# A change to a kernel

A Trainium2 kernel in Tile. Each change is traced through the code before it is run; then its result is given, and at the end why.

## The inputs

From the reference program:

~~~python
D_MODEL = 1024
BATCH = 1
SEQ = 256
DEPTH = 2
CONV_DIM = 512
CONV_WIDTH = 3
RET_HEADS = 4
RET_HEAD_DIM = 128
RET_DIM = RET_HEADS * RET_HEAD_DIM
GLA_HEADS = 4
GLA_KEY_HEAD_DIM = 64
GLA_VAL_HEAD_DIM = 128
GLA_KEY_DIM = GLA_HEADS * GLA_KEY_HEAD_DIM
GLA_VAL_DIM = GLA_HEADS * GLA_VAL_HEAD_DIM
GLA_GATE_RANK = 16
GLA_GATE_TAU = 16.0
N_BRANCHES = 3
CHUNK = 64
D_FF = (((8 * D_MODEL + 2) // 3 + 255) // 256) * 256
ROPE_BASE = 10000.0
EPS = 1e-6
IN_COLS = 3 * CONV_DIM + 4 * RET_DIM + 2 * GLA_KEY_DIM + 2 * GLA_VAL_DIM + GLA_GATE_RANK + N_BRANCHES * D_MODEL
kernel_name = "hybrid_conv_retention_gla_gated_block"
_drawn_inputs = setup_inputs
def setup_inputs(seed: int = 0) -> dict:
    key = jax.random.key(seed)
    ks = jax.random.split(key, 20)
    f32 = jnp.float32
    def normal(k, shape, scale):
        return jax.random.normal(k, shape, f32) * scale
    def gain(k, shape):
        return 1.0 + 0.1 * jax.random.normal(k, shape, f32)
    return {
        "x": normal(ks[0], (BATCH, SEQ, D_MODEL), 1.0),
        "positions": jnp.broadcast_to(jnp.arange(SEQ, dtype=jnp.int32), (BATCH, SEQ)),
        "norm_mix_pre": gain(ks[1], (DEPTH, D_MODEL)),
        "w_in": normal(ks[2], (DEPTH, D_MODEL, IN_COLS), D_MODEL ** -0.5),
        "conv_w": normal(ks[3], (DEPTH, CONV_WIDTH, CONV_DIM), CONV_WIDTH ** -0.5),
        "ret_gn_w": gain(ks[4], (DEPTH, RET_DIM)),
        "gla_w_a2": normal(ks[5], (DEPTH, GLA_GATE_RANK, GLA_KEY_DIM), GLA_GATE_RANK ** -0.5),
        "gla_b_a": normal(ks[6], (DEPTH, GLA_KEY_DIM), 0.1),
        "gla_gn_w": gain(ks[7], (DEPTH, GLA_VAL_DIM)),
        "w_branch_a": normal(ks[8], (DEPTH, CONV_DIM, D_MODEL), CONV_DIM ** -0.5),
        "w_branch_b": normal(ks[9], (DEPTH, RET_DIM, D_MODEL), RET_DIM ** -0.5),
        "w_branch_c": normal(ks[10], (DEPTH, GLA_VAL_DIM, D_MODEL), GLA_VAL_DIM ** -0.5),
        "w_out": normal(ks[11], (DEPTH, D_MODEL, D_MODEL), D_MODEL ** -0.5),
        "norm_mix_post": gain(ks[12], (DEPTH, D_MODEL)),
        "norm_ffn_pre": gain(ks[13], (DEPTH, D_MODEL)),
        "w_ffn_gate": normal(ks[14], (DEPTH, D_MODEL, D_FF), D_MODEL ** -0.5),
        "w_ffn_up": normal(ks[15], (DEPTH, D_MODEL, D_FF), D_MODEL ** -0.5),
        "w_ffn_down": normal(ks[16], (DEPTH, D_FF, D_MODEL), D_FF ** -0.5),
        "norm_ffn_post": gain(ks[17], (DEPTH, D_MODEL)),
    }
def setup_inputs(seed=0):
    import zlib
    import numpy as np
    out = dict(_drawn_inputs(seed))
    spreads = {}
    factors = {}
    for name, (base, spread) in spreads.items():
        noise = np.random.default_rng([zlib.crc32(name.encode()), seed]).standard_normal(out[name].shape)
        drawn = base * np.exp(spread * noise) if base else spread * noise
        out[name] = __import__('jax').numpy.asarray(drawn.astype(out[name].dtype))
    for name, factor in factors.items():
        out[name] = (out[name] * factor).astype(out[name].dtype)
    return out
~~~

## The kernel

This version passes the check below. Lines that stand in the diff are not repeated here, as marked.

~~~python
from contextlib import ExitStack
import numpy as np
import concourse.bass as bass
import concourse.tile as tile
from concourse import mybir
from concourse._compat import with_exitstack
F32 = mybir.dt.float32
F32R = mybir.dt.float32r
I32 = mybir.dt.int32
U8 = mybir.dt.uint8
AF = mybir.ActivationFunctionType
ALU = mybir.AluOpType
PSUM = bass.MemoryType.PSUM
P = 128
D = 1024
SEQ = 256
NT = SEQ // P
DEPTH = 2
# ... lines 19 to 28 stand in the diff
    1065353216, 1063104471, 1061157137, 1059470816, 1058010522, 1056527311, 1054337179, 1052440602,
    1050798235, 1049376004, 1047712804, 1045579757, 1043732615, 1042133056, 1040747895, 1038909397,
    1036831949, 1035032952, 1033475086, 1032126029, 1030116803, 1028093503, 1026341397, 1024824136,
    1023510242, 1021334738, 1019364176, 1017657739, 1016180025, 1014779187, 1012562929, 1010643729,
    1008981770, 1007542573, 1005959600, 1003801108, 1001931932, 1000313292, 998911607, 997151245,
    995049015, 993228559, 991652109, 990286959, 988353832, 986306396, 984533390, 982998030,
    981668463, 979567074, 977573004, 975846211, 974350870, 973033389, 970790694, 968848599,
    967166815, 965710450, 964208660, 962024421, 960132947, 958494999, 957076594, 955395299]
TWO_PI = [6.25, 0.03271484375, 0.000469207763671875, 1.2516975402832031e-06, 3.958120942115784e-09,
          9.094947017729282e-12, 1.1510792319313623e-12]
C_ID, C_DD, C_DO, C_IF, C_M, C_LM, C_END = 0, 128, 640, 1152, 1216, 2368, 3264
def shape_constants():
    i = np.arange(P)
    diff = (i[None, :] - i[:, None]).astype(np.float64)
    c = np.zeros((P, C_END), np.float32)
    c[:, C_ID:C_DD] = np.eye(P)
    for h in range(HEADS):
        g = 1.0 - 2.0 ** (-5.0 - h)
        c[:, C_DD + h * P:C_DD + (h + 1) * P] = np.where(diff >= 0, P ** -0.5 * g ** np.maximum(diff, 0), 0.0)
        c[:, C_DO + h * P:C_DO + (h + 1) * P] = P ** -0.5 * g ** (P + diff)
    c[:, C_IF:C_M] = np.array(INV_FREQ_BITS, np.uint32).view(np.float32)[None, :]
    m = np.zeros((9, P, P))
    tp, t = i[:, None], i[None, :]
    m[0] = tp > t
    for l in range(7):
        b = 1 << l
        mid = (t // (2 * b)) * 2 * b + b
        m[1 + l] = np.where(t >= mid, (tp >= mid) & (tp <= t), (tp > t) & (tp < mid))
    m[8] = tp <= t
    c[:, C_M:C_LM] = (m / 16.0).transpose(1, 0, 2).reshape(P, 9 * P)
    for l in range(7):
        b = 1 << l
        same = (tp // (2 * b)) == (t // (2 * b))
        c[:, C_LM + l * P:C_LM + (l + 1) * P] = same & (tp % (2 * b) < b) & (t % (2 * b) >= b)
    return c
# ... lines 64 to 98 stand in the diff
        for _ in range(n):
            self.issue()
@with_exitstack
def trunk(ctx: ExitStack, tc: tile.TileContext, ins, out):
    nc = tc.nc
    V, A, G, T = nc.vector, nc.scalar, nc.gpsimd, nc.tensor
    const = ctx.enter_context(tc.tile_pool(name="const", bufs=1))
    raw_pool = ctx.enter_context(tc.tile_pool(name="rawp", bufs=NRAW))
    wpool = ctx.enter_context(tc.tile_pool(name="wp", bufs=NSLOT))
    p1 = ctx.enter_context(tc.tile_pool(name="p1", bufs=1))
    sm = ctx.enter_context(tc.tile_pool(name="sm", bufs=4))
    ps = ctx.enter_context(tc.tile_pool(name="ps", bufs=1, space=PSUM))
    cnt = [0]
# ... lines 112 to 153 stand in the diff
                W.add(ins["w_ffn_down"][l], f * 512, n // P, nb * 512, 512)
# ... lines 155 to 172 stand in the diff
    G.memset(mhalf, -0.5)
    gaT = []
    for t in range(NT):
        g = const.tile([17, P], F32, tag=f"gaT{t}", name=f"gaT{t}")
        G.memset(g, 1.0)
        gaT.append(g)
    def rsqrt(v, n=1):
        G.tensor_tensor(v, v, mhalf[:, :n], ALU.pow)
    def mm3(acc, lhs, k, whi, wlo, kw, first, last):
        hi, lo = lhs
# ... lines 183 to 192 stand in the diff
            T.transpose(tp[:, c * P:(c + 1) * P], src[:, c * P:(c + 1) * P], ident)
        ho = hi[:, c0:c0 + n, :].rearrange("p k n -> p (k n)")
        lo_ = lo[:, c0:c0 + n, :].rearrange("p k n -> p (k n)")
        A.copy(ho, tp[:, :n * P])
        V.tensor_tensor(lo_, tp[:, :n * P], ho.bitcast(F32), ALU.subtract)
    def pair(kt, tag, bufs):
        return (p1.tile([P, kt, P], F32R, tag=tag + "hi", name=nm(tag + "hi"), bufs=bufs),
# ... lines 200 to 228 stand in the diff
            return gt(n)
        posf = sm.tile([P, NT], F32, tag="posf", name="posf")
        V.tensor_copy(posf, posi)
        r = tt()
        for t in range(NT):
            V.tensor_scalar(r[:, t * 64:(t + 1) * 64], cst[:, C_IF:C_M], posf[:, t:t + 1], None, ALU.mult)
        def rounded(src, mult, magic):
            o = tt()
            V.tensor_scalar(o, src, mult, None, ALU.mult)
            V.tensor_scalar(o, o, magic, None, ALU.add)
            V.tensor_scalar(o, o, magic, None, ALU.subtract)
            return o
        m0 = 12582912.0
        q = {}
        inv = float(np.float32(1.0 / (2.0 * np.pi)))
        full = rounded(r, inv, 2 * m0)
        q["h"] = rounded(full, 1.0, 4096 * m0)
        q["l"] = tt()
        V.tensor_tensor(q["l"], full, q["h"], ALU.subtract)
        for s in "h0 h1 h2 l0 h3 l1 Rm m0 m1 l2 m2 h4 l3 m3 h5 l4 h6 Rk k0 k1 k2 k3".split():
            if s[0] == "R":
                q[s[1]] = rounded(r, inv, m0)
            else:
                V.scalar_tensor_tensor(r, q[s[0]], -TWO_PI[int(s[1])], r, ALU.mult, ALU.add)
        lim = 3.1415925
        V.tensor_scalar(r, r, lim, -lim, ALU.min, ALU.max)
        c = tt()
        A.activation(c, r, AF.Abs)
        V.tensor_scalar(c, c, -1.0, float(np.float32(np.pi / 2)), ALU.mult, ALU.add)
        cos = const.tile([P, NT, 64], F32, tag="cos", name="cos")
        sin = const.tile([P, NT, 2, 64], F32, tag="sin", name="sin")
        A.activation(cos.rearrange("p t n -> p (t n)"), c, AF.Sin)
        A.activation(sin[:, :, 1, :], r.rearrange("p (t n) -> p t n", t=NT), AF.Sin)
        V.tensor_scalar(sin[:, :, 0, :], sin[:, :, 1, :], -1.0, None, ALU.mult)
# ... lines 263 to 318 stand in the diff
            o = gt(512, "qkT", 6)
# ... lines 320 to 333 stand in the diff
            A.copy(ghi, e)
            V.tensor_tensor(glo, e, ghi.bitcast(F32), ALU.subtract)
            gl.append((ghi, glo))
# ... lines 337 to 347 stand in the diff
                                    sin[:, t, s].unsqueeze(1).to_broadcast([P, 4, 64]), ALU.mult)
                G.tensor_tensor(a, a, b, ALU.add)
                tp = bank("tp")
                for c in range(4):
                    T.transpose(tp[:, c * P:(c + 1) * P], a[:, c * P:(c + 1) * P], ident)
                o = gt(512, "qkT", 6)
                A.copy(o, tp)
                outs.append(h4(o))
            return outs
        rqT = rotary_T(block())
        rkT = rotary_T(block())
        S_gla = {}
        cross = {}
        def par(S, o):
            return S.rearrange("p (a b n) -> p a b n", a=2, b=2)[:, :, o, :]
        def scores(S, jobs):
            accs = [bank("ac") for _ in range(2)]
            for i, (kq, _) in enumerate(jobs):
                for a in range(2):
                    for o in range(2):
                        r = slice(64 * o, 64 * o + 64)
                        c = (2 * i + a) * P
                        T.matmul(accs[o][:, c:c + P], kq[0][a][r], kq[1][a][r], start=True, stop=True)
            for i, (_, m) in enumerate(jobs):
                for o in range(2):
                    src = accs[o][:, i * 256:(i + 1) * 256].rearrange("p (a n) -> p a n", a=2)
                    if m == "diag":
                        V.tensor_tensor(par(S, o), src, ident.unsqueeze(1).to_broadcast([P, 2, P]), ALU.mult)
                    elif m == "all":
                        A.copy(par(S, o), src)
                    else:
                        V.copy_predicated(par(S, o), lmask[:, m - 1, :].unsqueeze(1).to_broadcast([P, 2, P]), src)
        for t in TS:
# ... lines 381 to 387 stand in the diff
                    acc = bank("ac")
                    rhs = mlev[:, m0:m0 + 4, :].rearrange("p l n -> p (l n)")
                    T.matmul(acc, gl[t][0][:, pr * P:(pr + 1) * P], rhs, start=True, stop=False)
                    T.matmul(acc, gl[t][1][:, pr * P:(pr + 1) * P], rhs, start=False, stop=True)
                    f = gt()
                    A.activation(f, acc, AF.Exp)
                    a = gt()
                    V.tensor_tensor(h4(a), h4(f), qkT[t][:, pr, :].unsqueeze(1).to_broadcast([P, 4, P]), ALU.mult)
                    V.tensor_tensor(h4(f), h4(f), qkT[t][:, 2 + pr, :].unsqueeze(1).to_broadcast([P, 4, P]),
                                    ALU.mult)
                    qf.append(h4(a))
                    kf.append(h4(f))
                for i in range(4):
# ... lines 401 to 407 stand in the diff
                    else:
                        jobs.append((([kf[a][:, i, :] for a in range(2)], [qf[a][:, i, :] for a in range(2)]), m))
                while jobs:
                    scores(S, jobs[:2])
                    jobs = jobs[2:]
        S_gla[(0, 1)] = gt(512, "S", 3)
        scores(S_gla[(0, 1)], [((cross[0], cross[8]), "all")])
        def drain(accs):
# ... lines 416 to 422 stand in the diff
            outs = []
            for t in TS:
                acc = bank("ac")
                for h in range(4):
                    for j in range(t + 1):
                        T.matmul(acc[:, h * P:(h + 1) * P], h4(S[(j, t)])[:, h, :], v[j][:, h, :],
# ... lines 429 to 456 stand in the diff
            for h in range(4):
                T.matmul(acc[:, h * P:(h + 1) * P], rkT[j][:, h, :], rqT[t][:, h, :], start=True, stop=True)
            S = gt(512, "S", 3)
            c = C_DD if j == t else C_DO
            V.tensor_tensor(S, acc, cst[:, c:c + 512], ALU.mult)
            S_ret[(j, t)] = S
# ... lines 463 to 471 stand in the diff
            mv = sm.tile([P, 4, 2], F32, tag="mv", name=nm("mv"))
            for h in range(4):
                V.bn_stats(st[:, h, :], o_ret[t][:, h * P:(h + 1) * P])
                V.bn_aggr(mv[:, h, :], st[:, h, :])
            rs = sm.tile([P, 4], F32, tag="rs4", name=nm("rs4"))
            G.tensor_scalar(rs, mv[:, :, 1], EPS, None, ALU.add)
            rsqrt(rs, 4)
            y = gt()
            for h in range(4):
# ... lines 481 to 493 stand in the diff
            A.copy(zT[:, :, 2 + t * P:2 + (t + 1) * P], h4(tp))
# ... lines 495 to 502 stand in the diff
            y = gt()
            for c in range(4):
                yc = y[:, c * P:(c + 1) * P]
                V.tensor_scalar(yc, zT[:, c, t * P:t * P + P], cw[:, c, 0:1], None, ALU.mult)
                for i in (1, 2):
                    V.scalar_tensor_tensor(yc, zT[:, c, t * P + i:t * P + i + P], cw[:, c, i:i + 1], yc,
                                           ALU.mult, ALU.add)
            V.tensor_tensor(y, y, tp, ALU.mult)
            yT = pair(4, "yT", 4)
            hi = yT[0].rearrange("p k n -> p (k n)")
            A.copy(hi, y)
            V.tensor_tensor(yT[1].rearrange("p k n -> p (k n)"), y, hi.bitcast(F32), ALU.subtract)
            yT_a.append(yT)
        merged = [gt(XW, "xs", 2)[:, :D] for _ in TS]
        mT = [None, None]
        for br in range(3):
            if br == 0:
                yT = yT_a
            else:
                yT = []
                for t in TS:
                    yT.append(pair(4, "yT", 4))
                    to_T((y_b, y_c)[br - 1][t], yT[t][0], yT[t][1], 0)
            sig = {}
# ... lines 527 to 534 stand in the diff
                c = slice(nb * 512, (nb + 1) * 512)
                s = sig[(nb, t)]
                if br == 0:
                    V.tensor_tensor(merged[t][:, c], s, acc, ALU.mult)
                else:
                    V.tensor_tensor(s, s, acc, ALU.mult)
                    (G if br == 1 else V).tensor_tensor(merged[t][:, c], merged[t][:, c], s, ALU.add)
# ... lines 542 to 597 stand in the diff
                gs = block(n)
                ups = block(n)
                for t in TS:
                    aT[(f, t)] = act(t, gs[t], ups[t], n)
            if f == 0:
                continue
            if f == 1:
                acc_d = [[bank("ac") for _ in range(2)] for _ in TS]
            if f < 5:
# ... lines 607 to 628 stand in the diff
def kernel(**inputs):
    import concourse.bacc as _bacc
    from concourse.bass_utils import run_bass_kernel_spmd as _run
    nc = _bacc.Bacc("TRN2", target_bir_lowering=False, num_devices=1)
    arrays, args = {}, {}
    named = [(n, np.ascontiguousarray(inputs[n])) for n in _INS] + [("consts", shape_constants())]
    for name, a in named:
# ... lines 636 to 642 stand in the diff
~~~

## The check

Each version is built for the chip and then run in the instruction-level simulator with its race detector on. The run must end, and the outputs must be finite and agree with the reference within bounds. A version can fail by a data race, a semaphore race, a deadlock, NaN or inf, wrong values, a read of memory that it has not written, or a refusal by the build. The simulator fills memory that was never written with NaN and refuses most reads of bytes that still belong to an earlier tile. Tile gives a tile its slot at its first write; tiles of one tag take their slots in the order in which the code first writes them, while other ready work may be reordered; a deadlock over slots is found when the kernel is built.

## Change 1, to the kernel above

~~~diff
--- before.py
+++ after.py
@@ -19,10 +19,12 @@
 HEADS = 4
 D_FF = 2816
 EPS = 1e-6
-UW = 2112
+UW = 1024
 XW = 4 * (SEQ + 2)
-NSLOT = 4
-NRAW = 2
+NSLOT = 8
+NRAW = 4
+W_AHEAD = 300
+URGENT = 600
 OFF = dict(cu=0, cb=512, cc=1024, rq=1536, rk=2048, rv=2560, rg=3072, gqk=3584,
            gv=4096, gr=4608, gate_a=5136, gate_b=6160, gate_c=7184)
 INV_FREQ_BITS = [
@@ -64,35 +66,36 @@
 class Weights:
     def __init__(self, tc, raw_pool, pool):
         self.tc, self.nc, self.raw_pool, self.pool = tc, tc.nc, raw_pool, pool
-        self.units, self.live, self.issued, self.next = [], {}, 0, 0
+        self.base = tc.cur_priority
+        self.units, self.blocks, self.live, self.issued, self.next = [], [], {}, 0, 0
     def add(self, ap2d, r0, nk, c0, n):
-        assert nk * n <= UW
-        self.units.append((ap2d, r0, nk, c0, n))
+        step = UW // n
+        us = []
+        for k in range(0, nk, step):
+            us.append((len(self.units), k))
+            self.units.append((ap2d, r0 + k * P, min(step, nk - k), c0, n))
+        self.blocks.append(us)
     def issue(self):
         if self.issued == len(self.units):
             return
         u = self.issued
         w, r0, nk, c0, n = self.units[u]
         nc = self.nc
-        with self.tc.high_priority():
+        with self.tc.high_priority(offset=min(W_AHEAD, max(self.tc.cur_priority - self.base, 0))):
             raw = self.raw_pool.tile([P, UW], F32, tag="raw", name=f"raw{u}")
-            rv = raw[:, :nk * n]
-            nc.sync.dma_start(out=rv.rearrange("p (k n) -> p k n", n=n),
-                              in_=w[r0:r0 + nk * P, c0:c0 + n].rearrange("(k p) n -> p k n", p=P))
             hi = self.pool.tile([P, UW], F32R, tag="whi", name=f"whi{u}")
             lo = self.pool.tile([P, UW], F32R, tag="wlo", name=f"wlo{u}")
-            nc.scalar.copy(hi[:, :nk * n], rv)
-            nc.vector.tensor_tensor(lo[:, :nk * n], rv, hi[:, :nk * n].bitcast(F32), ALU.subtract)
-        self.live[u] = (hi[:, :nk * n].rearrange("p (k n) -> p k n", n=n),
-                        lo[:, :nk * n].rearrange("p (k n) -> p k n", n=n), nk)
+            c = slice(0, nk * n)
+            nc.sync.dma_start(out=raw[:, c].rearrange("p (k n) -> p k n", n=n),
+                              in_=w[r0:r0 + nk * P, c0:c0 + n].rearrange("(k p) n -> p k n", p=P))
+            nc.scalar.copy(hi[:, c], raw[:, c])
+            nc.vector.tensor_tensor(lo[:, c], raw[:, c], hi[:, c].bitcast(F32), ALU.subtract)
+        self.live[u] = (hi[:, c].rearrange("p (k n) -> p k n", n=n), lo[:, c].rearrange("p (k n) -> p k n", n=n), nk)
         self.issued += 1
-    def start(self):
-        for _ in range(NSLOT):
-            self.issue()
     def take(self):
-        u = self.next
+        us = self.blocks[self.next]
         self.next += 1
-        return u
+        return us
     def get(self, u):
         return self.live[u]
     def done(self, n=1):
@@ -112,42 +115,46 @@
     def nm(s):
         cnt[0] += 1
         return f"{s}_{cnt[0]}"
-    def gt(cols=512, tag="gt", bufs=7, dt=F32):
+    def gt(cols=512, tag="gt", bufs=5, dt=F32):
         return p1.tile([P, cols], dt, tag=tag, name=nm(tag), bufs=bufs)
+    def ut():
+        return gt(512, "ut", 4)
     def bank(tag):
         return ps.tile([P, 512], F32, tag=tag, name=nm(tag), bufs={"mm": 3, "tp": 1, "ac": 4}[tag])
     def h4(ap):
         return ap.rearrange("p (h n) -> p h n", h=4)
     x_sb = [const.tile([P, D], F32, tag=f"x{t}", name=f"x{t}") for t in range(NT)]
-    for t in range(NT):
-        nc.sync.dma_start(out=x_sb[t], in_=ins["x"][0, t * P:(t + 1) * P, :])
     cst = const.tile([P, C_M], F32, tag="cst", name="cst")
-    A.dma_start(out=cst, in_=ins["consts"][:, :C_M])
+    W = Weights(tc, raw_pool, wpool)
     ident = cst[:, C_ID:C_DD]
+    with tc.high_priority():
+        nc.sync.dma_start(out=x_sb[0], in_=ins["x"][0, 0:P, :])
+        nc.sync.dma_start(out=ident, in_=ins["consts"][:, C_ID:C_DD])
     posi = const.tile([P, NT], I32, tag="posi", name="posi")
-    A.dma_start(out=posi, in_=ins["positions"][0].rearrange("(t p) -> p t", p=P))
     def norm_w(name, l):
         w = p1.tile([P, D], F32, tag="nw", name=nm("nw"), bufs=2)
         nc.sync.dma_start(out=w, in_=ins[name][l].partition_broadcast(P))
         return w
-    w_mix_pre = norm_w("norm_mix_pre", 0)
-    W = Weights(tc, raw_pool, wpool)
+    with tc.high_priority():
+        w_mix_pre = norm_w("norm_mix_pre", 0)
+    def load_rest():
+        nc.sync.dma_start(out=x_sb[1], in_=ins["x"][0, P:2 * P, :])
+        nc.sync.dma_start(out=posi, in_=ins["positions"][0].rearrange("(t p) -> p t", p=P))
+        nc.sync.dma_start(out=cst[:, C_DD:], in_=ins["consts"][:, C_DD:C_M])
     for l in range(DEPTH):
         w_in = ins["w_in"][l]
-        W.add(w_in, 0, 8, OFF["gr"], 264)
-        W.add(w_in, 0, 8, OFF["gr"] + 264, 264)
-        for nme in ("gqk", "rq", "rk", "gv", "rv", "rg", "cc", "cu", "cb"):
-            for half in range(2):
-                W.add(w_in, half * 512, 4, OFF[nme], 512)
+        W.add(w_in, 0, 8, OFF["gqk"], 512)
+        W.add(w_in, 0, 8, OFF["gr"], 256)
+        W.add(w_in, 0, 8, OFF["gr"] + 256, 272)
+        for nme in ("rq", "rk", "rv", "rg", "gv", "cc", "cu", "cb"):
+            W.add(w_in, 0, 8, OFF[nme], 512)
         for br in "abc":
             for nb in range(2):
-                for half in range(2):
-                    W.add(w_in, half * 512, 4, OFF["gate_" + br] + nb * 512, 512)
+                W.add(w_in, 0, 8, OFF["gate_" + br] + nb * 512, 512)
             for nb in range(2):
                 W.add(ins["w_branch_" + br][l], 0, 4, nb * 512, 512)
         for nb in range(2):
-            for half in range(2):
-                W.add(ins["w_out"][l], half * 512, 4, nb * 512, 512)
+            W.add(ins["w_out"][l], 0, 8, nb * 512, 512)
         def down(f):
             n = min(512, D_FF - f * 512)
             for nb in range(2):
@@ -155,18 +162,25 @@
         for f in range(6):
             n = min(512, D_FF - f * 512)
             for wn in ("w_ffn_gate", "w_ffn_up"):
-                for half in range(2):
-                    W.add(ins[wn][l], half * 512, 4, f * 512, n)
+                W.add(ins[wn][l], 0, 8, f * 512, n)
             if 1 <= f:
                 down(f - 1)
         down(5)
-    W.start()
-    mraw = raw_pool.tile([P, UW], F32, tag="raw", name="mraw")
-    A.dma_start(out=mraw[:, :C_END - C_M], in_=ins["consts"][:, C_M:])
+    for u in range(NSLOT):
+        W.issue()
+        if u == 1:
+            load_rest()
     mlev = const.tile([P, 9, P], F32R, tag="mlev", name="mlev")
-    G.tensor_copy(mlev.rearrange("p l n -> p (l n)"), mraw[:, :9 * P])
     lmask = const.tile([P, 7, P], U8, tag="lmask", name="lmask")
-    G.tensor_copy(lmask.rearrange("p l n -> p (l n)"), mraw[:, 9 * P:C_END - C_M])
+    mflat, lflat = mlev.rearrange("p l n -> p (l n)"), lmask.rearrange("p l n -> p (l n)")
+    for i in range(2):
+        mraw = raw_pool.tile([P, UW], F32, tag="raw", name=f"mraw{i}")
+        nc.sync.dma_start(out=mraw, in_=ins["consts"][:, C_M + i * UW:C_M + (i + 1) * UW])
+        if i == 0:
+            G.tensor_copy(mflat[:, :UW], mraw)
+        else:
+            G.tensor_copy(mflat[:, UW:], mraw[:, :9 * P - UW])
+            G.tensor_copy(lflat, mraw[:, 9 * P - UW:])
     one = const.tile([P, 1], F32, tag="one", name="one")
     G.memset(one, 1.0)
     mhalf = const.tile([P, 4], F32, tag="mhalf", name="mhalf")
@@ -183,10 +197,14 @@
         T.matmul(acc, hi[:, k, :], whi[:, kw, :], start=first, stop=False)
         T.matmul(acc, hi[:, k, :], wlo[:, kw, :], start=False, stop=False)
         T.matmul(acc, lo[:, k, :], whi[:, kw, :], start=False, stop=last)
-    def run_unit(acc, lhs, u, k0, ktot):
-        whi, wlo, nk = W.get(u)
-        for k in range(nk):
-            mm3(acc, lhs, k0 + k, whi, wlo, k, k0 + k == 0, k0 + k == ktot - 1)
+    def run(acc, lhs, us, first=True, last=True, done=False):
+        for i, (u, k0) in enumerate(us):
+            whi, wlo, nk = W.get(u)
+            for k in range(nk):
+                mm3(acc, lhs, k0 + k, whi, wlo, k, first and k0 + k == 0,
+                    last and i == len(us) - 1 and k == nk - 1)
+            if done:
+                W.done()
     def to_T(src, hi, lo, c0, n=4):
         tp = bank("tp")
         for c in range(n):
@@ -200,29 +218,36 @@
                 p1.tile([P, kt, P], F32R, tag=tag + "lo", name=nm(tag + "lo"), bufs=bufs))
     def pre_norm(t, w):
         xs = gt(XW, "xs", 2)[:, :D]
+        hT = pair(8, f"hT{t}", 1)
+        for c in range(2):
+            cs = slice(c * 512, (c + 1) * 512)
+            V.tensor_tensor(xs[:, cs], x_sb[t][:, cs], w[:, cs], ALU.mult)
+            to_T(xs[:, cs], hT[0], hT[1], 4 * c)
         ss = sm.tile([P, 1], F32, tag="ss", name=nm("ss"))
-        A.activation(xs, x_sb[t], AF.Square, scale=1.0 / 32.0, accum_out=ss)
         rs = sm.tile([P, 1], F32, tag="rs", name=nm("rs"))
+        junk = gt(XW, "xs", 2)[:, :D]
+        A.activation(junk, x_sb[t], AF.Square, scale=1.0 / 32.0, accum_out=ss)
         G.tensor_scalar(rs, ss, EPS, None, ALU.add)
         rsqrt(rs)
-        V.scalar_tensor_tensor(xs, x_sb[t], rs, w, ALU.mult, ALU.mult)
-        hT = pair(8, f"hT{t}", 1)
-        for c in range(2):
-            to_T(xs[:, c * 512:(c + 1) * 512], hT[0], hT[1], 4 * c)
-        return hT
-    def post_norm(t, banks, w):
+        return hT, rs
+    def post_norm(t, banks, w, after=None):
         ss = sm.tile([P, 2], F32, tag="ss2", name=nm("ss2"))
+        rs = sm.tile([P, 1], F32, tag="rs", name=nm("rs"))
+        tmp = []
         for nb in range(2):
+            c = slice(nb * 512, (nb + 1) * 512)
+            o = ut()
+            V.tensor_tensor(o, banks[nb], w[:, c], ALU.mult)
+            tmp.append(o)
             junk = gt()
             A.activation(junk, banks[nb], AF.Square, scale=1.0 / 32.0, accum_out=ss[:, nb:nb + 1])
-        rs = sm.tile([P, 1], F32, tag="rs", name=nm("rs"))
         G.tensor_scalar(rs, ss[:, 0:1], ss[:, 1:2], EPS, ALU.add, ALU.add)
         rsqrt(rs)
         for nb in range(2):
             c = slice(nb * 512, (nb + 1) * 512)
-            tmp = gt()
-            V.scalar_tensor_tensor(tmp, banks[nb], rs, w[:, c], ALU.mult, ALU.mult)
-            V.tensor_tensor(x_sb[t][:, c], x_sb[t][:, c], tmp, ALU.add)
+            V.scalar_tensor_tensor(x_sb[t][:, c], tmp[nb], rs, x_sb[t][:, c], ALU.mult, ALU.add)
+            if after:
+                after(c)
     def trig():
         n = NT * 64
         def tt():
@@ -263,56 +288,44 @@
         return cos, sin
     TS = range(NT)
     with tc.high_priority():
-        hT = [pre_norm(t, w_mix_pre) for t in TS]
+        hT, rstd = zip(*[pre_norm(t, w_mix_pre) for t in TS])
     cos, sin = trig()
     for l in range(DEPTH):
         w_post = norm_w("norm_mix_post", l)
-        gnw = {}
-        for nme in ("ret_gn_w", "gla_gn_w"):
-            w = p1.tile([P, 512], F32, tag=nme, name=nm(nme))
+        def gn_w(nme):
+            w = p1.tile([P, 512], F32, tag="gnw", name=nm("gnw"))
             nc.sync.dma_start(out=w, in_=ins[nme][l].partition_broadcast(P))
-            gnw[nme] = w
+            return w
         wa = p1.tile([17, 256], F32, tag="wa", name=nm("wa"))
         nc.sync.dma_start(out=wa[0:16, :], in_=ins["gla_w_a2"][l])
         nc.sync.dma_start(out=wa[16:17, :], in_=ins["gla_b_a"][l].rearrange("(o n) -> o n", o=1))
         cw = p1.tile([P, 4, 3], F32, tag="cw", name=nm("cw"))
         for i in range(3):
             nc.sync.dma_start(out=cw[:, :, i], in_=ins["conv_w"][l, i].rearrange("(c p) -> p c", p=P))
+        def urgent():
+            return tc.high_priority(offset=URGENT)
+        def drain1(o, acc, t):
+            with urgent():
+                A.activation(o, acc, AF.Identity, scale=rstd[t])
         def block(width=512):
-            us = [W.take(), W.take()]
+            us = W.take()
             accs = [bank("mm") for _ in TS]
-            for h, u in enumerate(us):
+            for i in range(len(us)):
                 for t in TS:
-                    run_unit(accs[t][:, :width], hT[t], u, 4 * h, 8)
-                W.done()
+                    run(accs[t][:, :width], hT[t], us[i:i + 1], last=i == len(us) - 1, done=t == 1)
             return accs
-        us = [W.take() for _ in range(4)]
+        us = [W.take() for _ in range(2)]
         gr_sb, qkT = [], []
         for t in TS:
+            acc = bank("mm")
+            run(acc, hT[t], us[0], done=t == 1)
+            qk = ut()
+            drain1(qk, acc, t)
+            acc = bank("mm")
+            run(acc[:, :256], hT[t], us[1], done=t == 1)
             g = gt(512, "long", 6)
-            ga_sb = sm.tile([P, 16], F32, tag="ga", name=nm("ga"))
-            acc = bank("mm")
-            run_unit(acc[:, :264], hT[t], us[0], 0, 8)
-            if t == 1:
-                W.done()
-            A.copy(g[:, :264], acc[:, :264])
-            acc = bank("mm")
-            run_unit(acc[:, :264], hT[t], us[1], 0, 8)
-            if t == 1:
-                W.done()
-            A.copy(ga_sb, acc[:, 248:264])
-            A.copy(g[:, 264:512], acc[:, :248])
+            drain1(g[:, :256], acc[:, :256], t)
             gr_sb.append(g)
-            tp = bank("tp")
-            T.transpose(tp[:16, :P], ga_sb, ident)
-            A.copy(gaT[t][0:16, :], tp[:16, :P])
-            acc = bank("mm")
-            for h in range(2):
-                run_unit(acc, hT[t], us[2 + h], 4 * h, 8)
-                if t == 1:
-                    W.done()
-            qk = gt()
-            A.copy(qk, acc)
             tp = bank("tp")
             for c in range(4):
                 T.transpose(tp[:, c * P:(c + 1) * P], qk[:, c * P:(c + 1) * P], ident)
@@ -320,14 +333,26 @@
             A.activation(o[:, :256], tp[:, :256], AF.Copy, scale=0.125)
             A.copy(o[:, 256:], tp[:, 256:])
             qkT.append(h4(o))
+        for t, acc in enumerate(block(272)):
+            ga_sb = sm.tile([P, 16], F32, tag="ga", name=nm("ga"))
+            drain1(ga_sb, acc[:, 256:272], t)
+            drain1(gr_sb[t][:, 256:512], acc[:, :256], t)
+            tp = bank("tp")
+            T.transpose(tp[:16, :P], ga_sb, ident)
+            A.copy(gaT[t][0:16, :], tp[:16, :P])
         gl = []
+        table = None
         for t in TS:
             z = bank("ac")[:, :256]
             T.matmul(z, gaT[t], wa, start=True, stop=True)
             e = gt(256)
-            A.activation(e, z, AF.Abs)
-            A.activation(e, e, AF.Exp, scale=-1.0)
-            A.activation(e, e, AF.Ln, bias=one)
+            i = A.activation(e, z, AF.Abs)
+            if t == 0:
+                with tc.issue_after(i.ins):
+                    table = A.preload_act_table_set("natural_log_exp_and_others")
+            with tc.issue_after(table.ins):
+                A.activation(e, e, AF.Exp, scale=-1.0)
+                A.activation(e, e, AF.Ln, bias=one)
             V.scalar_tensor_tensor(e, z, 0.0, e, ALU.min, ALU.subtract)
             ghi = gt(256, "ghi", 2, F32R)
             glo = gt(256, "glo", 2, F32R)
@@ -337,11 +362,12 @@
         def rotary_T(accs):
             outs = []
             for t in TS:
-                a, b = gt(), gt()
-                x4 = accs[t].rearrange("p (h s n) -> p h s n", h=4, s=2)
+                x, a, b = ut(), gt(), gt()
+                drain1(x, accs[t], t)
+                x4 = x.rearrange("p (h s n) -> p h s n", h=4, s=2)
                 a4 = a.rearrange("p (h s n) -> p h s n", h=4, s=2)
                 b4 = b.rearrange("p (h s n) -> p h s n", h=4, s=2)
-                V.tensor_tensor(a.rearrange("p (h n) -> p h n", h=8), accs[t].rearrange("p (h n) -> p h n", h=8),
+                V.tensor_tensor(a.rearrange("p (h n) -> p h n", h=8), x.rearrange("p (h n) -> p h n", h=8),
                                 cos[:, t].unsqueeze(1).to_broadcast([P, 8, 64]), ALU.mult)
                 for s in range(2):
                     V.tensor_tensor(b4[:, :, s, :], x4[:, :, 1 - s, :],
@@ -381,7 +407,7 @@
             S = gt(512, "S", 3)
             S_gla[(t, t)] = S
             jobs = [(([qkT[t][:, 2 + a, :] for a in range(2)], [qkT[t][:, a, :] for a in range(2)]), "diag")]
-            for half in range(2):
+            for half in ((1, 0) if t == 0 else (0, 1)):
                 m0 = t + 4 * half
                 qf, kf = [], []
                 for pr in range(2):
@@ -401,7 +427,7 @@
                     m = m0 + i
                     if m in (0, 8):
                         src = kf if m == 0 else qf
-                        c = gt(256, "cross", 2)
+                        c = gt(256, "ghi" if m == 0 else "glo", 2)
                         for pr in range(2):
                             G.tensor_copy(c[:, pr * P:(pr + 1) * P], src[pr][:, i, :])
                         cross[m] = [c[:, pr * P:(pr + 1) * P] for pr in range(2)]
@@ -416,7 +442,7 @@
             vs = []
             for t in TS:
                 v = gt(512, "long", 6)
-                A.copy(v, accs[t])
+                drain1(v, accs[t], t)
                 vs.append(h4(v))
             return vs
         def attend(S, v):
@@ -429,28 +455,12 @@
                                  start=(j == 0), stop=(j == t))
                 outs.append(acc)
             return outs
-        def gated(o, raw, w):
-            s = gt()
-            A.activation(s, raw, AF.Sigmoid)
-            V.tensor_tensor(s, raw, s, ALU.mult)
+        def gated(o, raw, w, f):
+            s = ut()
+            with urgent():
+                A.activation(s, raw, AF.Sigmoid, scale=f)
+                V.scalar_tensor_tensor(s, raw, f, s, ALU.mult, ALU.mult)
             G.tensor_tensor(o, s, w, ALU.mult)
-        gv = drain(block())
-        o_gla = attend(S_gla, gv)
-        y_c = []
-        for t in TS:
-            ss = sm.tile([P, 4], F32, tag="ss4", name=nm("ss4"))
-            y = gt()
-            for h in range(4):
-                A.activation(y[:, h * P:(h + 1) * P], o_gla[t][:, h * P:(h + 1) * P], AF.Square,
-                             scale=0.125, accum_out=ss[:, h:h + 1])
-            rs = sm.tile([P, 4], F32, tag="rs4", name=nm("rs4"))
-            G.tensor_scalar(rs, ss, 0.5, EPS, ALU.mult, ALU.add)
-            rsqrt(rs, 4)
-            y = gt()
-            V.tensor_tensor(h4(y), h4(o_gla[t]), rs.unsqueeze(2).to_broadcast([P, 4, P]), ALU.mult)
-            gated(gr_sb[t], gr_sb[t], gnw["gla_gn_w"])
-            V.tensor_tensor(gr_sb[t], gr_sb[t], y, ALU.mult)
-            y_c.append(gr_sb[t])
         S_ret = {}
         for j, t in ((0, 0), (0, 1), (1, 1)):
             acc = bank("ac")
@@ -463,9 +473,10 @@
         rv = drain(block())
         o_ret = attend(S_ret, rv)
         y_b = []
+        w_gn = gn_w("ret_gn_w")
         for t, a in enumerate(block()):
             g = gt(512, "long", 6)
-            gated(g, a, gnw["ret_gn_w"])
+            gated(g, a, w_gn, rstd[t])
             y_b.append(g)
         for t in TS:
             st = sm.tile([P, 4, 6], F32, tag="st", name=nm("st"))
@@ -481,13 +492,32 @@
                 c = slice(h * P, (h + 1) * P)
                 V.tensor_scalar(y[:, c], o_ret[t][:, c], mv[:, h, 0:1], rs[:, h:h + 1], ALU.subtract, ALU.mult)
             V.tensor_tensor(y_b[t], y, y_b[t], ALU.mult)
+        gv = drain(block())
+        o_gla = attend(S_gla, gv)
+        y_c = []
+        w_gn = gn_w("gla_gn_w")
+        for t in TS:
+            ss = sm.tile([P, 4], F32, tag="ss4", name=nm("ss4"))
+            y = gt()
+            for h in range(4):
+                A.activation(y[:, h * P:(h + 1) * P], o_gla[t][:, h * P:(h + 1) * P], AF.Square,
+                             scale=0.125, accum_out=ss[:, h:h + 1])
+            rs = sm.tile([P, 4], F32, tag="rs4", name=nm("rs4"))
+            G.tensor_scalar(rs, ss, 0.5, EPS, ALU.mult, ALU.add)
+            rsqrt(rs, 4)
+            y = gt()
+            V.tensor_tensor(h4(y), h4(o_gla[t]), rs.unsqueeze(2).to_broadcast([P, 4, P]), ALU.mult)
+            gated(gr_sb[t], gr_sb[t], w_gn, 1.0)
+            V.tensor_tensor(gr_sb[t], gr_sb[t], y, ALU.mult)
+            y_c.append(gr_sb[t])
         cc = drain(block())
         cu = block()
         zT = gt(XW, "xs", 2).rearrange("p (c n) -> p c n", c=4)
         G.memset(zT[:, :, 0:2], 0.0)
         for t in TS:
-            z = gt()
-            V.tensor_tensor(z, cc[t].rearrange("p h n -> p (h n)"), cu[t], ALU.mult)
+            z = ut()
+            with urgent():
+                V.scalar_tensor_tensor(z, cu[t], rstd[t], cc[t].rearrange("p h n -> p (h n)"), ALU.mult, ALU.mult)
             tp = bank("tp")
             for c in range(4):
                 T.transpose(tp[:, c * P:(c + 1) * P], z[:, c * P:(c + 1) * P], ident)
@@ -495,8 +525,8 @@
         cb = block()
         yT_a = []
         for t in TS:
-            b = gt()
-            A.copy(b, cb[t])
+            b = ut()
+            drain1(b, cb[t], t)
             tp = bank("tp")
             for c in range(4):
                 T.transpose(tp[:, c * P:(c + 1) * P], b[:, c * P:(c + 1) * P], ident)
@@ -527,8 +557,9 @@
             for nb in range(2):
                 accs = block()
                 for t in TS:
-                    s = gt()
-                    A.activation(s, accs[t], AF.Sigmoid)
+                    s = ut()
+                    with urgent():
+                        A.activation(s, accs[t], AF.Sigmoid, scale=rstd[t])
                     sig[(nb, t)] = s
             us = [W.take(), W.take()]
             def merge(nb, t, acc):
@@ -542,56 +573,46 @@
             order = [(nb, t) for nb in range(2) for t in TS] if br < 2 else [(nb, t) for t in TS for nb in range(2)]
             for nb, t in order:
                 acc = bank("mm")
-                run_unit(acc, yT[t], us[nb], 0, 4)
-                if t == 1:
-                    W.done()
-                merge(nb, t, acc)
+                run(acc, yT[t], us[nb], done=t == 1)
+                with urgent():
+                    merge(nb, t, acc)
                 if br == 2:
                     if nb == 0:
                         mT[t] = pair(8, f"hT{t}", 1)
                     to_T(merged[t][:, nb * 512:(nb + 1) * 512], mT[t][0], mT[t][1], 4 * nb)
         w_ffn_pre = norm_w("norm_ffn_pre", l)
-        us = [W.take() for _ in range(4)]
-        hT = []
+        us = [W.take() for _ in range(2)]
+        nxt = []
         for t in TS:
             banks = [bank("ac") for _ in range(2)]
             for nb in range(2):
-                for h in range(2):
-                    run_unit(banks[nb], mT[t], us[2 * nb + h], 4 * h, 8)
-                    if t == 1:
-                        W.done()
+                run(banks[nb], mT[t], us[nb], done=t == 1)
             with tc.high_priority():
                 post_norm(t, banks, w_post)
-                hT.append(pre_norm(t, w_ffn_pre))
+                nxt.append(pre_norm(t, w_ffn_pre))
+        hT, rstd = zip(*nxt)
         w_post = norm_w("norm_ffn_post", l)
         if l + 1 < DEPTH:
             w_mix_pre = norm_w("norm_mix_pre", l + 1)
         acc_d = None
         aT = {}
         def act(t, g, u, n):
-            s = gt()
-            A.activation(s[:, :n], g[:, :n], AF.Silu)
-            V.tensor_tensor(s[:, :n], s[:, :n], u[:, :n], ALU.mult)
+            s = ut()
+            with urgent():
+                A.activation(s[:, :n], g[:, :n], AF.Silu, scale=rstd[t])
+                V.scalar_tensor_tensor(s[:, :n], u[:, :n], rstd[t], s[:, :n], ALU.mult, ALU.mult)
             yT = pair(4, "yT", 4)
             to_T(s, yT[0], yT[1], 0, n // P)
             return yT
-        def down_unit(acc, lhs, u, first, last):
-            whi, wlo, nk = W.get(u)
-            for k in range(nk):
-                mm3(acc, lhs, k, whi, wlo, k, first and k == 0, last and k == nk - 1)
         for f in range(6):
             n = min(512, D_FF - f * 512)
             if f == 0:
-                us = [W.take() for _ in range(4)]
-                gu = []
+                us = [W.take() for _ in range(2)]
                 for t in TS:
                     pr = []
                     for b in range(2):
                         acc = bank("mm")
-                        for h in range(2):
-                            run_unit(acc[:, :n], hT[t], us[2 * b + h], 4 * h, 8)
-                            if t == 1:
-                                W.done()
+                        run(acc[:, :n], hT[t], us[b], done=t == 1)
                         pr.append(acc)
                     aT[(f, t)] = act(t, pr[0], pr[1], n)
             else:
@@ -607,22 +628,22 @@
                 us = [W.take(), W.take()]
                 for nb in range(2):
                     for t in TS:
-                        down_unit(acc_d[t][nb], aT[(f - 1, t)], us[nb], f == 1, False)
-                    W.done()
+                        run(acc_d[t][nb], aT[(f - 1, t)], us[nb], f == 1, False, done=t == 1)
         us = [W.take() for _ in range(4)]
-        hT = []
-        for t in TS:
-            for f, uu in ((4, us[:2]), (5, us[2:])):
-                for nb in range(2):
-                    down_unit(acc_d[t][nb], aT[(f, t)], uu[nb], False, f == 5)
-                    if t == 1:
-                        W.done()
+        nxt = []
+        for t in TS:
+            for nb in range(2):
+                for f in (4, 5):
+                    run(acc_d[t][nb], aT[(f, t)], us[2 * (f - 4) + nb], False, f == 5, done=t == 1)
             with tc.high_priority():
-                post_norm(t, acc_d[t], w_post)
                 if l + 1 < DEPTH:
-                    hT.append(pre_norm(t, w_mix_pre))
+                    post_norm(t, acc_d[t], w_post)
+                    nxt.append(pre_norm(t, w_mix_pre))
                 else:
-                    nc.sync.dma_start(out=out[0, t * P:(t + 1) * P, :], in_=x_sb[t])
+                    post_norm(t, acc_d[t], w_post,
+                              lambda c: nc.sync.dma_start(out=out[0, t * P:(t + 1) * P, c], in_=x_sb[t][:, c]))
+        if nxt:
+            hT, rstd = zip(*nxt)
 _INS = ["x", "positions", "norm_mix_pre", "w_in", "conv_w", "ret_gn_w", "gla_w_a2", "gla_b_a", "gla_gn_w",
         "w_branch_a", "w_branch_b", "w_branch_c", "w_out", "norm_mix_post", "norm_ffn_pre", "w_ffn_gate",
         "w_ffn_up", "w_ffn_down", "norm_ffn_post"]
@@ -636,7 +657,7 @@
         arrays[f"in_{name}_dram"] = a
         args[name] = nc.dram_tensor(f"in_{name}_dram", a.shape, mybir.dt.from_np(a.dtype), kind="ExternalInput").ap()
     out = nc.dram_tensor("out_0_dram", (1, SEQ, D), F32, kind="ExternalOutput").ap()
-    with tile.TileContext(nc) as tc:
+    with tile.TileContext(nc, schedule_with_timeline_sim=True) as tc:
         trunk(tc, args, out)
     r = _run(nc, [arrays], core_ids=[0])
     return r.results[0]["out_0_dram"]
~~~

### Trace

1. The diff, hunk by hunk.
- Constants: UW 2112→1024, NSLOT 4→8, NRAW 2→4, plus two priority offsets. Touches tags raw, whi, wlo.
- Weights: `add` cuts a block into units of `UW // n` row groups; `take` returns a list of (unit, k0).
- Setup: `gt` bufs 7→5, new tag ut with 4, split loads of x, ident, posi and cst, new block order, mask table through two raw tiles.
- `run` replaces `run_unit` and `down_unit`. `pre_norm` returns `hT, rs`, unscaled; `post_norm` stores into ut first.
- Layer head: gnw becomes one tag; `drain1` scales by `rstd[t]`; gqk is taken before gr; a preload of the activation table is added.
- GLA: half order for t = 0; cross moves to tags ghi/glo.
- The block `gv = drain(block())`, `o_gla = attend(S_gla, gv)` and y_c moves from before S_ret to after y_b.
- Conv, gates, FFN and tail: ut tiles, `done=t == 1`, order of the final down loop, chunked output stores, `schedule_with_timeline_sim=True`.

2. Space. raw, whi and wlo went from 2·8448 + 8·8448 = 84480 bytes to 4·4096 + 16·4096 = 81920. gt loses 4096, ut adds 8192, gnw loses 2048, cross loses 2048. The net is −2560 bytes per partition, so the footprint shrinks.

3. Unit arithmetic. For n = 512, step is 2, so 8 row groups give 4 units; n = 256 gives 2 units of 4; n = 272 gives 3, 3, 2 (816 columns at most). A down block of 4 gives 2 units, and the last (n = 256, 2 groups) gives 1. Every unit fits 1024 columns, and `k0 + k` in `run` indexes hT correctly because k0 is the stored k.

4. Do the 8 weight slots suffice where t = 0 reads without `done`? First loop: 4 + 2 = 6 units. w_out: 2·4 = 8. f == 0: 8. Final downs: 2+2+1+1 = 6. `issued` is the number of `done` calls plus 8, so each unit is in `live` before `get`. The final loop releases units out of order, but the waiting loads are not needed by the matmuls that release them.

5. Block order against takes: gqk, gr, gr+256 (272), rq, rk, rv, rg, gv, cc, cu, cb. The code takes two, then block(272), two rotaries, rv, the `block()` in the y_b loop, gv, cc, cu, cb. These agree. gr+256 with 272 columns ends at 4608 + 528 = 5136, the start of gate_a, and `acc[:, 256:272]` holds the 16 gate columns.

6. Masks: C_M + 2·1024 = 3264 = C_END. The first tile fills mflat[:, :1024]; the second gives 128 columns to mflat and 896 = 7·128 to lflat. Every byte is written before use.

7. Tag rs has 4 slots, with two rstd tiles living a whole phase. At the mixer's end A0, A1, P0, B0 fill the slots; P1 needs one, and P0 is done or A0's last read (the gate sigmoids) precedes. No block.

8. Trig on gt with 5 slots: r, full, h, l, m are first written; k needs a slot, and full was last read for l. The scheduler takes slots from a free pool, so this goes on. sig holds 4 ut tiles at once, equal to the 4 slots, and merges free them.

9. cross on ghi: at t = 0 the half order (1, 0) puts m = 0 in the last half, after both halves' matmuls that read `gl[0]`. The copy therefore finds ghi of t = 0 releasable. cross[8] on glo comes after `gl[0][1]`'s last read. Both close.

10. The moved block and tag S. The lines are `S = gt(512, "S", 3)` for S_gla[(0,0)] and S_gla[(1,1)], `S_gla[(0, 1)] = gt(512, "S", 3)`, and in the S_ret loop again `S = gt(512, "S", 3)`. The diff alters none of these counts. After the GLA scores all 3 slots hold S_gla tiles. Who frees them? Only `attend(S_gla, gv)` reads them finally, as `h4(S[(j, t)])` for (0,0), (0,1), (1,1). Before the change that call stood ahead of S_ret; now it stands after `o_ret = attend(S_ret, rv)` and y_b.

11. Can the scheduler pull the GLA attend ahead of the stuck S_ret write? The first S_ret write, `V.tensor_tensor(S, acc, cst[...], ALU.mult)`, waits for an S_gla release. That release needs the matmuls of `attend(S_gla, gv)`, which first-write `bank("ac")` tiles. In code order the ac tiles go: three S_ret score banks, two o_ret banks, then two o_gla banks. Tiles of one tag are first written in code order, so o_gla's first write follows o_ret's. o_ret's first matmul reads S_ret[(0,0)], which is the waiting tile. The cycle is S_ret(0,0) → S_gla release → o_gla bank → o_ret bank → S_ret(0,0).

12. Is there an independent second cycle, in case that ordering were loosened? Tag long has 6 slots: gr_sb 2, rv 2, g of y_b 2. `gv` asks for the seventh. gr_sb is held for y_c, g for y_b, and rv is read by `attend(S_ret, rv)`, which needs S_ret. So gv gets no slot until S_ret exists, and S_ret gets none until gv has been used. This cycle needs no ordering in tag ac; it needs gr_sb, rv and g to hold their slots before gv, and the S_gla tiles theirs before S_ret, which code order gives. g itself can fill: `gated` needs only rg banks, rstd, w_gn and ut.

13. Could any S_gla tile be freed earlier? S_gla[(0,1)] and both diagonal tiles are all read by that same attend, for t = 0 or t = 1. `scores` only writes them. The part-shown lines of `drain` and the GLA loop do not change the slot counts printed at each tile call. Nothing frees a slot.

14. Remaining places. f ≥ 1: ups[1] is the fourth mm tile on 3 banks, and waits for the Silu on gs[0], which needs only gs[0], rstd and a ut slot; it closes. The final loop finishes each bank's group with `last` only at f == 5, and acc_d occupies 4 separate ac banks, so a start flag in one bank does not clear another's bits, as the Trainium skill's PSUM page confines the clear to the bank and quadrants written. `drain1` and `gated` read PSUM with a single PSUM operand each, legal for VectorE and ScalarE. The scaled conv product `z` reads cu from PSUM and cc from SBUF, also legal.

15. Weighing. The cycle on tag S is met on every schedule in layer 0, and doubled by the one on tag long. It is found while the scheduler orders the kernel, before any simulated run could show values. No competing fault was found in the printed lines. The forecast is a deadlock over slots at build.

Verdict before the run: it deadlocks (chance of passing: 3 in 100).

### Result

The version deadlocked.

~~~text
DeadlockException: Deadlock detected!
Tile cw_395_4090 (needed by I-4091, InstDMACopy from kernel.py::304) is waiting for a slot of tag 'cw' of pool 'p1' (bufs=1); all of that tag's slots are held by cw_27_256.
Tile nw_287_2599 (needed by I-2600, InstDMACopy from kernel.py::136) is waiting for a slot of tag 'nw' of pool 'p1' (bufs=2); all of that tag's slots are held by nw_254_2371, nw_25_251.
Tile S_130_933 (needed by I-934, InstTensorTensor from kernel.py::471) is waiting for a slot of tag 'S' of pool 'p1' (bufs=3); all of that tag's slots are held by S_102_825, S_126_919, S_78_731.
Tile gnw_530_5091 (needed by I-5092, InstDMACopy from kernel.py::297) is waiting for a slot of tag 'gnw' of pool 'p1' (bufs=1); all of that tag's slots are held by gnw_509_4875.
Tile long_158_1239 (needed by I-1240, InstActivation from kernel.py::309) is waiting for a slot of tag 'long' of pool 'p1' (bufs=6); all of that tag's slots are held by long_137_1023, long_138_1025, long_144_1117, long_146_1122, long_31_312, long_37_410.
Tile mm_174_1292 (needed by I-1299, InstMatmult from kernel.py::197) is waiting for a slot of tag 'mm' of pool 'ps' (bufs=3); all of that tag's slots are held by mm_156_1165, mm_157_1166, mm_173_1291.
Tile whi37_1306 (needed by I-1309, InstTensorCopy from kernel.py::91) is waiting for a slot of tag 'whi' of pool 'wp' (bufs=8); all of that tag's slots are held by whi29_1058, whi30_1076, whi31_1094, whi32_1112, whi33_1180, whi34_1198, whi35_1216, whi36_1234.
Tile raw41_1383 (needed by I-1386, InstDMACopy from kernel.py::89) is waiting for a slot of tag 'raw' of pool 'rawp' (bufs=4); all of that tag's slots are held by raw37_1305, raw38_1323, raw39_1341, raw40_1359.
If the tiles on a line above must be live at the same time, raise bufs= for their tag or give some of them another tag.
  line 660, in kernel: with tile.TileContext(nc, schedule_with_timeline_sim=True) as tc:
~~~

## Trying a fix

Steps 10 and 11: S_130_933 is the first S_ret tile; S_102_825, S_126_919 and S_78_731 are the S_gla tiles. Step 12: long_158_1239 is gv. S_ret needs slots outside tag S; qkT has two spent GLA tiles, and rotary tiles free the third.

~~~diff
--- before.py
+++ after.py
@@ -467,5 +467,5 @@
             for h in range(4):
                 T.matmul(acc[:, h * P:(h + 1) * P], rkT[j][:, h, :], rqT[t][:, h, :], start=True, stop=True)
-            S = gt(512, "S", 3)
+            S = gt(512, "qkT", 6)
             c = C_DD if j == t else C_DO
             V.tensor_tensor(S, acc, cst[:, c:c + 512], ALU.mult)
~~~

The GLA scores finish with both qkT tiles, so (0,0) and (0,1) get their slots; after the second score rqT[0] and rkT[0] are spent, so (1,1) gets one. rv then frees two long slots for gv. Shape, dtype and bufs match tag qkT, so no bytes are added. The remaining risk is a later fault, which the deadlock hid; layer 1's qkT tiles merely wait for the retention products. Chance of passing: 82 in 100.

The patched version passed the check.

The run confirms that `gt(512, "qkT", 6)` closes the deadlock and that nothing else fails the check; the patched version was not run on a chip. The patch cures the fault and keeps the change whole. It gives up a little freedom: `S_ret` writes now wait for the last readers of older qkT tiles. The try says that S_ret needs slots outside tag S; it needs only slots that no S_gla tile holds. A tag of its own with three slots, or three more slots for tag S, would avoid the new waits, but the 6144 bytes do not fit unless other tags give up bytes; neither was run.

## Why change 1 failed

The rule, from the code's tags and the message, is that a slot stays taken until its tile's last accessor. A tile that waits for that slot may therefore feed nothing that the last accessor needs.

Before the change, `o_gla = attend(S_gla, gv)` stood ahead of the S_ret loop, so all three S slots came free first. The cw, nw, gnw, mm, whi and raw lines are likely work backed up behind the circle.

On a chip. The build stops while the instructions are being ordered, so no program exists and nothing reaches a chip.

The trace in hindsight. The forecast was right, by the true cause. Step 10 decided it, counting the held S tiles and finding that their last reader now follows S_ret. Step 11's leg through tag ac rests on first-write order inside the tag; it follows from the rule given under "The check", but no ac tile is listed as waiting, so the message does not show it. Step 12's count of long matches the message, and its circle needs no ac leg. It is independent of the order in tag ac, as the step asks, but it runs through the same wait of S_ret for tag S. Step 15's "doubled" can therefore mean only a second way back to that wait, not a second fault: the patched version leaves tag long alone and passes. Step 13 leaned lightly on partly shown lines, without harm.

To carry over. When a change moves a consumer block behind another block whose tiles share its inputs' tag, recount that tag: name the last reader of each held tile and check that it does not need, through data or through the slots of any tag, the tile that is waiting.
